# A change to a kernel

A Trainium2 kernel in Tile for eight cores. Each change is traced through the code before it is run; then its result is given, and at the end why.

## The inputs

From the reference program:

~~~python
D_MODEL = 2048
BATCH = 1
SEQ = 256
DEPTH = 1
CHUNK = 64
D_MIX = D_MODEL
HEAD_DIM = 128
LRU_HEADS = 6
D_LRU = LRU_HEADS * HEAD_DIM
CONV_A = 4
LRU_C = 8.0
CONV_GROUPS = 4
D_CONV = CONV_GROUPS * HEAD_DIM
CONV_B = 3
SB_HEADS = 6
D_SB = SB_HEADS * HEAD_DIM
Q_BLOCK = 128
IN_SPLIT_SIZES = (D_LRU, D_LRU, D_CONV, D_CONV, D_CONV, D_SB, D_SB, D_SB)
D_IN = 2 * D_LRU + 3 * D_CONV + 3 * D_SB
N_GROUPS = 4
EXPERTS_PER_GROUP = 8
N_EXPERTS = N_GROUPS * EXPERTS_PER_GROUP
TOP_K = 2
D_EXPERT = 512
ROW_BLOCK = 128
EPS = 1e-6
kernel_name = 'hymba_style_rglru_shortconv_stickbreak_hiermoe'
_drawn_inputs = setup_float32
def setup_float32(seed: int = 0) -> dict:
    key = jax.random.key(0)
    ks = jax.random.split(key, 24)
    f32 = jnp.float32
    nrm = lambda k, shape, sc: jax.random.normal(k, shape, f32) * sc
    u = jax.random.uniform(ks[9], (DEPTH, D_LRU), f32, minval=0.9, maxval=0.999)
    sig = u ** (1.0 / LRU_C)
    lam = jnp.log(sig) - jnp.log1p(-sig)
    return {
        'x': jax.random.normal(ks[0], (BATCH, SEQ, D_MODEL), f32),
        'norm_mix': 1.0 + nrm(ks[1], (DEPTH, D_MODEL), 0.1),
        'w_in': nrm(ks[2], (DEPTH, D_MODEL, D_IN), D_MODEL ** -0.5),
        'conv_a_w': nrm(ks[3], (DEPTH, CONV_A, D_LRU), CONV_A ** -0.5),
        'conv_a_b': nrm(ks[4], (DEPTH, D_LRU), 0.02),
        'lru_wa': nrm(ks[5], (DEPTH, LRU_HEADS, HEAD_DIM, HEAD_DIM), HEAD_DIM ** -0.5),
        'lru_ba': nrm(ks[6], (DEPTH, D_LRU), 0.02),
        'lru_wx': nrm(ks[7], (DEPTH, LRU_HEADS, HEAD_DIM, HEAD_DIM), HEAD_DIM ** -0.5),
        'lru_bx': nrm(ks[8], (DEPTH, D_LRU), 0.02),
        'lru_lam': lam,
        'conv_b_w': nrm(ks[10], (DEPTH, CONV_B, D_CONV), CONV_B ** -0.5),
        'q_norm': 1.0 + nrm(ks[11], (DEPTH, HEAD_DIM), 0.1),
        'k_norm': 1.0 + nrm(ks[12], (DEPTH, HEAD_DIM), 0.1),
        'mix_norm': 1.0 + nrm(ks[13], (DEPTH, D_MIX), 0.1),
        'w_out': nrm(ks[14], (DEPTH, D_MIX, D_MODEL), D_MIX ** -0.5),
        'norm_ffn': 1.0 + nrm(ks[15], (DEPTH, D_MODEL), 0.1),
        'w_router_group': nrm(ks[16], (DEPTH, D_MODEL, N_GROUPS), D_MODEL ** -0.5),
        'b_router_group': nrm(ks[17], (DEPTH, N_GROUPS), 0.01),
        'w_router_expert': nrm(ks[18], (DEPTH, D_MODEL, N_EXPERTS), D_MODEL ** -0.5),
        'b_router_expert': nrm(ks[19], (DEPTH, N_EXPERTS), 0.01),
        'w_gate': nrm(ks[20], (DEPTH, N_EXPERTS, D_MODEL, D_EXPERT), D_MODEL ** -0.5),
        'w_up': nrm(ks[21], (DEPTH, N_EXPERTS, D_MODEL, D_EXPERT), D_MODEL ** -0.5),
        'w_down': nrm(ks[22], (DEPTH, N_EXPERTS, D_EXPERT, D_MODEL), D_EXPERT ** -0.5),
    }
def setup_float32(seed=0):
    import zlib
    import numpy as np
    out = dict(_drawn_inputs(seed))
    spreads = {}
    factors = {'lru_ba': 8.0, 'lru_bx': 8.0, 'b_router_group': 8.0, 'b_router_expert': 4.225}
    for name, (base, spread) in spreads.items():
        noise = np.random.default_rng([zlib.crc32(name.encode()), seed]).standard_normal(out[name].shape)
        drawn = base * np.exp(spread * noise) if base else spread * noise
        out[name] = __import__('jax').numpy.asarray(drawn.astype(out[name].dtype))
    for name, factor in factors.items():
        out[name] = (out[name] * factor).astype(out[name].dtype)
    return out
def setup_inputs():
    return {k: jnp.asarray(v).astype(jnp.bfloat16) for k, v in setup_float32(0).items()}
~~~

## The kernel

This version passes the check below.

~~~python
import numpy as np
import concourse.bass as bass
from concourse import mybir
from concourse.libnrt import PhysicalAddress
from concourse.replica_groups import get_dma_mask_from_physical, logical_to_physical_core_id
BF = mybir.dt.bfloat16
F32 = mybir.dt.float32
F16 = mybir.dt.float16
ACT = mybir.ActivationFunctionType
OP = mybir.AluOpType
AX = mybir.AxisListType
EN = mybir.EngineType
GROUP = [list(range(8))]
D, T, C, CP = 2048, 256, 48, 64
EPS = 1e-6
NEG = -30000.0
def input_shard_spec():
    eight = ("core_a", "core_b", "hbm")
    return {
        "w_gate": (None, eight, None, None),
        "w_up": (None, eight, None, None),
        "w_down": (None, eight, None, None),
        "w_out": (None, None, eight),
        "w_router_group": (None, eight, None),
        "w_router_expert": (None, eight, None),
    }
def kernel(tc, ins, outs):
    nc = tc.nc
    out = outs[0]
    V, S, P, G = nc.vector, nc.scalar, nc.tensor, nc.gpsimd
    def rows(ap, n):
        return ap.rearrange("(a b) -> a b", b=n)
    with tc.sbuf_pool(name="wp", bufs=9) as wp, tc.sbuf_pool(name="cp", bufs=1) as cp, tc.psum_pool(
        name="ps", bufs=4
    ) as ps:
        mxg = tc.sbuf_pool(name="mx", bufs=1)
        mx = tp = mxg.__enter__()
        def wslot(name):
            return wp.tile([128, 8192], BF, name=name, tag="w")
        def psa(shape, dt=F32, name="pa"):
            return ps.tile(shape, dt, name=name, tag="a")
        def psb(shape, dt=F32, name="pb"):
            return ps.tile(shape, dt, name=name, tag="b")
        order = tc.manual_schedule(engines={EN.PE, EN.Activation, EN.DVE, EN.Pool})
        order.__enter__()
        def within(v, hi):
            return nc.s_assert_within(v, 0, hi, skip_runtime_bounds_check_because="the core index is in range(8)")
        role, pids = {}, {}
        for eng, key in ((V, EN.DVE), (P, EN.PE), (G, EN.Pool), (S, EN.Activation)):
            pids[key] = eng.snap(eng.partition_id())
            role[key] = eng.snap(within(2 - pids[key] // 3, 2))
        tc.switch_hint(role, 3, "role")
        idb = cp.tile([128, 128], BF, name="idb")
        idh = cp.tile([128, 128], F16, name="idh")
        idf = cp.tile([128, 128], F32, name="idf")
        xh = wslot("xh")
        xt = xh[:, 0:4096].rearrange("p (t d) -> p t d", t=2)
        hT = xh[:, 4096:8192].bitcast(F16).rearrange("p (k t) -> p k t", k=16)
        for tt in range(2):
            for h in range(2):
                nc.sync.dma_start(out=xt[:, tt, h * 1024 : (h + 1) * 1024], in_=ins["x"][0, tt * 128 : (tt + 1) * 128, h * 1024 : (h + 1) * 1024])
        nm = cp.tile([16, 128], BF, name="nm")
        prm = cp.tile([26, 128], BF, name="prm")
        apid, gpid = pids[EN.Activation], pids[EN.Pool]
        spid = nc.sync.partition_id()
        sa, sb, so_ = spid // 3, spid // 6, (spid % 3) * 256
        offs = [
            so_ - sa * 3072 + sb * 4608 + 3072,
            so_ - sa * 3072 + sb * 4352 + 3840,
            so_ - sa * 1024 + 4608,
        ]
        offs = [within(o, 5376 - 256) for o in offs]
        winA, winB = wslot("winA"), wslot("winB")
        wv = [
            (winA if j < 2 else winB)[:, (j % 2) * 4096 : (j % 2 + 1) * 4096].rearrange("p (k c) -> p k c", k=16)
            for j in range(3)
        ]
        def win(j, h, eng, offs):
            eng.dma_start(
                out=wv[j][:, h * 8 : h * 8 + 8, :],
                in_=ins["w_in"][0, h * 1024 : h * 1024 + 1024, bass.ds(offs[j], 256)].rearrange("(k p) c -> p k c", p=128),
            )
        lw = mx.tile([128, 2, 2, 128], BF, name="lw")
        for j in range(2):
            win(j, 0, nc.sync, offs)
            win(j, 1, nc.sync, offs)
        wrb = mx.tile([128, 2, 36], BF, name="wrb")
        nc.sync.dma_start(out=wrb[:, :, 0:4], in_=ins["w_router_group"][0].rearrange("(p k) f -> p k f", p=128))
        nc.sync.dma_start(out=wrb[:, :, 4:36], in_=ins["w_router_expert"][0].rearrange("(p k) f -> p k f", p=128))
        nfo = mx.tile([128, 2], BF, name="nfo")
        nc.sync.dma_start(out=nfo[:], in_=ins["norm_ffn"][0, bass.ds(spid * 256, 256)].rearrange("(p k) -> p k", p=128))
        brw = cp.tile([1, 36], BF, name="brw")
        nc.sync.dma_start(out=brw[:, 0:4], in_=ins["b_router_group"][0:1, :])
        nc.sync.dma_start(out=brw[:, 4:36], in_=ins["b_router_expert"][0:1, :])
        prf = cp.tile([16, 128], BF, name="prf")
        nc.sync.dma_start(out=prf[:], in_=rows(ins["norm_ffn"][0, :], 128))
        wo = winB[:, 4096:8192].rearrange("p (c f) -> p c f", c=16)
        yg = mx.tile([128, 8, 512], F16, name="yg")
        w_out = ins["w_out"][0].rearrange("(c p) f -> p c f", p=128)
        for h in range(4):
            nc.sync.dma_start(out=wo[:, h * 4 : h * 4 + 4, :], in_=w_out[:, h * 4 : h * 4 + 4, :])
        stream = []
        def paced(o, i):
            ins_ = nc.sync.dma_start(out=o, in_=i)
            stream.append(ins_)
            if len(stream) > 4:
                tc.add_manual_dep(
                    ins_.ins,
                    stream[-5].ins.name,
                    mybir.DependencyInfo(mybir.DependencyClass.Sync, mybir.DependencyReason.DATA),
                    reason="pace",
                )
        gw, uw, dw = [], [], []
        for e in range(4):
            for lst, n in ((gw, "w_gate"), (uw, "w_up")):
                w = wslot(f"{n}{e}")
                wr = w[:].rearrange("p (k f) -> p k f", k=16)
                src = ins[n][0, e].rearrange("(k p) f -> p k f", p=128)
                for c in range(8):
                    paced(wr[:, c * 2 : c * 2 + 2, :], src[:, c * 2 : c * 2 + 2, :])
                lst.append(wr)
        for n in range(4):
            w = wslot(f"w_down{n}")
            wr = w[:].rearrange("p (e k f) -> p e k f", e=4, k=4)
            nh = 2 if n == 3 else 1
            for h in range(nh):
                w_ = 512 // nh
                for e in range(4):
                    src = ins["w_down"][0, e, :, n * 512 + h * w_ : n * 512 + (h + 1) * w_].rearrange("(k p) f -> p k f", p=128)
                    for c in range(2 // nh):
                        k0, k1 = c * 2 * nh, (c + 1) * 2 * nh
                        paced(wr[:, e, k0:k1, h * w_ : (h + 1) * w_], src[:, k0:k1, :])
            dw.append(wr)
        onesb = cp.tile([128, 128], BF, name="onesb")
        nones = cp.tile([128, 128], BF, name="nones")
        epsT = cp.tile([128, 1], F32, name="epsT")
        tiny = cp.tile([128, 1], F32, name="tiny")
        tri = cp.tile([128, 128], BF, name="tri")
        negU = cp.tile([128, 128], BF, name="negU")
        nmT = cp.tile([128, 16], F32, name="nmT")
        ss = cp.tile([128, 2, 2], F32, name="ss")
        rst = cp.tile([128, 2], F32, name="rst")
        xres = mx.tile([128, 2, 256], BF, name="xres")
        xs = yg[:].rearrange("p a b -> p (a b)").rearrange("p (t d) -> p t d", t=2)
        def begin():
            nc.scalar.dma_start(out=nm[:], in_=rows(ins["norm_mix"][0, :], 128))
            S.preload_act_table_set("natural_log_exp_and_others")
            ao_ = (apid % 3) * 256
            nc.scalar.dma_start(out=prm[0:8, :], in_=ins["conv_a_w"][0, :, bass.ds(ao_, 256)].rearrange("k (h c) -> k h c", h=2))
            nc.scalar.dma_start(out=prm[8:10, :], in_=rows(ins["conv_a_b"][0, bass.ds(ao_, 256)], 128))
            G.memset(idh[:], 0.0)
            G.affine_select(out=idh[:], in_=idh[:], pattern=[[-1, 128]], compare_op=OP.not_equal, fill=1.0, base=0, channel_multiplier=1)
            ga_, gb_, go_ = gpid // 3, gpid // 6, (gpid % 3) * 256
            for i, n in enumerate(["lru_lam", "lru_ba", "lru_bx"]):
                nc.gpsimd.dma_start(out=prm[10 + 2 * i : 12 + 2 * i, :], in_=rows(ins[n][0, bass.ds(go_, 256)], 128))
            nc.gpsimd.dma_start(out=prm[16:22, :], in_=ins["conv_b_w"][0, :, bass.ds((gpid // 7) * 256, 256)].rearrange("k (h c) -> k h c", h=2))
            nc.gpsimd.dma_start(out=prm[22:23, :], in_=ins["q_norm"][0:1, :])
            nc.gpsimd.dma_start(out=prm[23:24, :], in_=ins["k_norm"][0:1, :])
            nc.gpsimd.dma_start(out=prm[24:26, :], in_=rows(ins["mix_norm"][0, bass.ds(within(go_ - ga_ * 1280 + gb_ * 2048 + 1280, 2048 - 256), 256)], 128))
            V.memset(onesb[:], 1.0)
            V.memset(nones[:], -1.0)
            V.memset(epsT[:], EPS)
            V.memset(tiny[:], 1e-19)
            V.tensor_copy(idb[:], idh[:])
            V.tensor_copy(idf[:], idh[:])
            G.affine_select(out=tri[:], in_=onesb[:], pattern=[[1, 128]], compare_op=OP.is_gt, fill=0.0, base=0, channel_multiplier=-1)
            G.affine_select(out=negU[:], in_=nones[:], pattern=[[-1, 128]], compare_op=OP.is_ge, fill=0.0, base=0, channel_multiplier=1)
            npT = psa([128, 16], BF, name="nmT_ps")
            P.transpose(npT[:], nm[:], idb[0:16, 0:16])
            V.tensor_copy(nmT[:], npT[:])
            for tt in range(2):
                for h in range(2):
                    S.activation(out=xs[:, tt, h * 1024 : (h + 1) * 1024], in_=xt[:, tt, h * 1024 : (h + 1) * 1024], func=ACT.Square, accum_out=ss[:, tt, h : h + 1])
                V.tensor_tensor(out=ss[:, tt, 0:1], in0=ss[:, tt, 0:1], in1=ss[:, tt, 1:2], op=OP.add)
                S.activation(out=rst[:, tt : tt + 1], in_=ss[:, tt, 0:1], func=ACT.Ln, scale=1.0 / D, bias=epsT[:])
                S.activation(out=rst[:, tt : tt + 1], in_=rst[:, tt : tt + 1], func=ACT.Exp, scale=-0.5)
                V.tensor_scalar(out=xs[:, tt, :], in0=xt[:, tt, :], scalar1=rst[:, tt : tt + 1], scalar2=None, op0=OP.mult)
            for q in range(8):
                tt, kq = q // 4, q % 4
                pt = (psa if q % 2 else psb)([128, 4, 128], F16, name="xT_ps")
                for kk in range(4):
                    P.transpose(pt[:, kk, :], xs[:, tt, (kq * 4 + kk) * 128 : (kq * 4 + kk + 1) * 128], idh[:])
                if q % 4 in (0, 1):
                    V.tensor_tensor(out=hT[:, kq * 4 : kq * 4 + 4, tt * 128 : (tt + 1) * 128], in0=pt[:], in1=nmT[:, kq * 4 : kq * 4 + 4].unsqueeze(2).to_broadcast([128, 4, 128]), op=OP.mult)
                else:
                    for kk in range(4):
                        S.activation(out=hT[:, kq * 4 + kk, tt * 128 : (tt + 1) * 128], in_=pt[:, kk, :], func=ACT.Copy, scale=nmT[:, kq * 4 + kk : kq * 4 + kk + 1])
        yn = mx.tile([128, 2 * T], F16, name="yn")
        def proj_ch(j, h):
            p_ = psb([128, T], name="proj_ps")
            for k in range(16):
                P.matmul(p_[:], lhsT=wv[j][:, k, h * 128 : (h + 1) * 128], rhs=hT[:, k, :], start=(k == 0), stop=(k == 15))
            return p_
        def proj_tok(p_, j, half):
            for tt in range(2):
                for k in range(half * 8, half * 8 + 8):
                    P.matmul(p_[:, tt, :], lhsT=hT[:, k, tt * 128 : (tt + 1) * 128], rhs=wv[j][:, k, :], start=(half == 0 and tt == 0 and k == 0), stop=(half == 1 and tt == 1 and k == 15), skip_group_check=True)
        def ptrans(pool):
            pT = psa([128, 26], BF, name="prmT_ps")
            P.transpose(pT[:], prm[:], idb[0:26, 0:26])
            pr_ = pool.tile([128, 26], F32, name="pr")
            V.tensor_copy(pr_[:], pT[:])
            return pr_
        def ynorm(pool, pr_, src, lny=None):
            ysq = pool.tile([128, 2, T], BF, name="ysq")
            lny = lny or pool.tile([128, 2, T], F32, name="lny")
            yss = [psa([128, T], name="yss_ps") for _ in range(2)]
            for s in range(2):
                S.activation(out=ysq[:, s, :], in_=src[s], func=ACT.Square)
                P.matmul(yss[s][:], lhsT=onesb[:], rhs=ysq[:, s, :], start=True, stop=True)
            for s in range(2):
                S.activation(out=lny[:, s, :], in_=yss[s][:], func=ACT.Ln, scale=1.0 / 128, bias=epsT[:])
                S.activation(out=lny[:, s, :], in_=lny[:, s, :], func=ACT.Exp, scale=-0.5)
                V.scalar_tensor_tensor(out=yn[:, s * T : (s + 1) * T], in0=src[s], scalar=pr_[:, 24 + s : 25 + s], in1=lny[:, s, :], op0=OP.mult, op1=OP.mult)
        begin()
        for arm in tc.Switch(role, 3, "role"):
            with tc.sbuf_pool(name=f"arm{arm}", bufs=1) as ap_:
                def t_(name, dt=F32, shape=(128, 2, T)):
                    return ap_.tile(list(shape), dt, name=name)
                if arm != 1:
                    po = within((gpid % 3) * 256 - (gpid // 3) * 1024 + 4608, 5376 - 256)
                    for h in range(2):
                        win(2, h, nc.gpsimd, {2: po})
                else:
                    hs = gpid % 3
                    for i, n in enumerate(["lru_wa", "lru_wx"]):
                        nc.gpsimd.dma_start(out=lw[:, i, :, :], in_=ins[n][0, bass.ds(within(hs * 2, 4), 2), :, :].rearrange("a i j -> i a j"))
                if arm == 2:
                    q_ps, k_ps, v_ps = (psb([128, 2, T], name="proj_ps") for _ in range(3))
                    ngm = t_("ngm", BF, (128, 128))
                    V.tensor_scalar(out=ngm[:], in0=tri[:], scalar1=-1.0, scalar2=-NEG, op0=OP.add, op1=OP.mult)
                    proj_tok(q_ps, 0, 0)
                    proj_tok(q_ps, 0, 1)
                    for tt in range(2):
                        for k in range(16):
                            P.matmul(k_ps[:, tt, :], lhsT=hT[:, k, tt * 128 : (tt + 1) * 128], rhs=wv[1][:, k, :], start=(tt == 0 and k == 0), stop=(tt == 1 and k == 15), skip_group_check=True)
                    def norm(nme, src, t0, t1):
                        n = t1 - t0
                        v4 = src[:, t0:t1, :].rearrange("p t (h c) -> p (t h) c", h=2)
                        sq = t_(f"{nme}sq{t0}", F32, (128, 2 * n, 128))
                        nr = t_(f"{nme}nr{t0}", F32, (128, n, 2))
                        nf = nr[:].rearrange("p t h -> p (t h)")
                        S.activation(out=sq[:], in_=v4, func=ACT.Square)
                        V.tensor_reduce(out=nf, in_=sq[:], axis=AX.X, op=OP.add)
                        S.activation(out=nr[:], in_=nr[:], func=ACT.Ln, scale=1.0 / 128, bias=epsT[:])
                        S.activation(out=nr[:], in_=nr[:], func=ACT.Exp, scale=-0.5)
                        sc = t_(f"{nme}sc{t0}", F16, (128, 2 * n, 128))
                        if n == 2:
                            V.tensor_tensor(out=sc[:], in0=v4, in1=nf.unsqueeze(2).to_broadcast([128, 4, 128]), op=OP.mult)
                        else:
                            V.tensor_scalar(out=sc[:, 0, :], in0=v4[:, 0, :], scalar1=nf[:, 0:1], scalar2=None, op0=OP.mult)
                            S.activation(out=sc[:, 1, :], in_=v4[:, 1, :], func=ACT.Copy, scale=nf[:, 1:2])
                        return sc
                    def flip(dst, sc, t0):
                        for t in range(sc.shape[1] // 2):
                            for h in range(2):
                                P.transpose(dst[:, h, (t0 + t) * 128 : (t0 + t + 1) * 128], sc[:, t * 2 + h, :], idh[:])
                    qn, kn = t_("qT", F16), t_("kT", F16)
                    qs = norm("q", q_ps, 0, 2)
                    k0 = norm("k", k_ps, 0, 1)
                    pr = ptrans(ap_)
                    gqk = t_("gqk", F32, (128, 1))
                    V.scalar_tensor_tensor(out=gqk[:], in0=pr[:, 22:23], scalar=float(128.0**-0.5), in1=pr[:, 23:24], op0=OP.mult, op1=OP.mult)
                    tq, tk = psa([128, 2, T], F16, name="qT_ps"), psa([128, 2, T], F16, name="kT_ps")
                    flip(tq, qs, 0)
                    V.tensor_scalar(out=qn[:], in0=tq[:], scalar1=gqk[:], scalar2=None, op0=OP.mult)
                    flip(tk, k0, 0)
                    k1 = norm("k", k_ps, 1, 2)
                    proj_tok(v_ps, 2, 0)
                    flip(tk, k1, 1)
                    S.activation(out=kn[:, 0, :], in_=tk[:, 0, :], func=ACT.Copy)
                    V.tensor_copy(kn[:, 1, :], tk[:, 1, :])
                    mm = lambda o, l, r, st=False, sp=False: P.matmul(o, lhsT=l, rhs=r, start=st, stop=sp, skip_group_check=True)
                    Zs, az, L, W = [], [], [], []
                    for h in range(2):
                        Z = psa([128, 384], name="Z_ps")
                        mm(Z[:, 0:128], idb[:], ngm[:], st=True)
                        mm(Z[:, 256:384], idb[:], ngm[:])
                        mm(Z[:, 0:256], kn[:, h, 0:128], qn[:, h, :])
                        mm(Z[:, 256:384], kn[:, h, 128:256], qn[:, h, 128:256])
                        Zs.append(Z)
                        az.append(t_(f"az{h}", F32, (128, 384)))
                        L.append(t_(f"L{h}", F16, (128, 384)))
                        W.append(t_(f"W{h}", F16, (128, 384)))
                    S.activation(out=az[0][:], in_=Zs[0][:], func=ACT.Abs)
                    S.activation(out=az[1][:], in_=Zs[1][:], func=ACT.Abs)
                    proj_tok(v_ps, 2, 1)
                    for h in range(2):
                        S.activation(out=az[h][:], in_=az[h][:], func=ACT.Exp, scale=-1.0)
                        S.activation(out=az[h][:], in_=az[h][:], func=ACT.Ln, bias=1.0)
                        V.scalar_tensor_tensor(out=L[h][:], in0=Zs[h][:], scalar=0.0, in1=az[h][:], op0=OP.max, op1=OP.add)
                    vt = t_("vt", F16)
                    V.tensor_copy(vt[:], v_ps[:])
                    for h in range(2):
                        Z = Zs[h]
                        mm(Z[:, 0:256], negU[:], L[h][:, 0:256])
                        mm(Z[:, 128:256], nones[:], L[h][:, 256:384])
                        mm(Z[:, 256:384], negU[:], L[h][:, 256:384], sp=True)
                        S.activation(out=W[h][:], in_=Z[:], func=ACT.Exp)
                    ysrc = []
                    for h in range(2):
                        yc = psb([128, T], name="yc_ps")
                        mm(yc[:], vt[:, 0, h * 128 : (h + 1) * 128], W[h][:, 0:256], st=True)
                        mm(yc[:, 128:256], vt[:, 1, h * 128 : (h + 1) * 128], W[h][:, 256:384], sp=True)
                        ysrc.append(yc[:])
                    ynorm(ap_, pr, ysrc)
                elif arm == 1:
                    xpad = t_("xpad", F16, (128, 2, 4 + T))
                    V.memset(xpad[:, :, 0:4], 0.0)
                    xa_ps = [proj_ch(0, h) for h in range(2)]
                    pr = ptrans(ap_)
                    col = lambda i: pr[:, i : i + 1]
                    spl, spn, sp8 = t_("spl", F32, (128, 2)), t_("spn", F32, (128, 2)), t_("sp8", F32, (128, 2, 2))
                    lam = pr[:, 10:12]
                    S.activation(out=spl[:], in_=lam, func=ACT.Abs)
                    S.activation(out=spl[:], in_=spl[:], func=ACT.Exp, scale=-1.0)
                    S.activation(out=spl[:], in_=spl[:], func=ACT.Ln, bias=1.0)
                    S.preload_act_table_set("sigmoid_and_others")
                    dg = t_("dg", BF, (128, 4, 2, 128))
                    for k in range(4):
                        for h in range(2):
                            V.tensor_scalar(out=dg[:, k, h, :], in0=idb[:], scalar1=col(2 * k + h), scalar2=None, op0=OP.mult)
                    V.tensor_scalar(out=spn[:], in0=lam, scalar1=-1.0, scalar2=0.0, op0=OP.mult, op1=OP.max)
                    V.tensor_tensor(out=spl[:], in0=spl[:], in1=spn[:], op=OP.add)
                    V.tensor_scalar(out=sp8[:, 0, :], in0=spl[:], scalar1=8.0, scalar2=None, op0=OP.mult)
                    V.tensor_scalar(out=sp8[:, 1, :], in0=spl[:], scalar1=-8.0, scalar2=None, op0=OP.mult)
                    ga_ps = [proj_ch(1, 0)]
                    for h in range(2):
                        V.tensor_copy(xpad[:, h, 4:], xa_ps[h][:])
                    xac, xab = t_("xac"), t_("xab", F16)
                    g2, tg = t_("g2"), t_("tg")
                    r_, i_, th = t_("r_"), t_("i_"), t_("th")
                    cps = []
                    for h in range(2):
                        cps.append(psa([128, T], name="conv_ps"))
                        for k in range(4):
                            P.matmul(cps[h][:], lhsT=dg[:, k, h, :], rhs=xpad[:, h, 1 + k : 1 + k + T], start=(k == 0), stop=(k == 3))
                        S.activation(out=xab[:, h, :], in_=cps[h][:], func=ACT.Identity, bias=col(8 + h))
                    gps = []
                    for h in range(2):
                        gp = psa([128, 2, T], name="gate_ps")
                        for i in range(2):
                            P.matmul(gp[:, i, :], lhsT=lw[:, i, h, :], rhs=xab[:, h, :], start=True, stop=True)
                        gps.append(gp)
                        S.activation(out=r_[:, h, :], in_=gp[:, 0, :], func=ACT.Sigmoid, bias=col(12 + h))
                        S.activation(out=th[:, h, :], in_=r_[:, h, :], func=ACT.Tanh, scale=sp8[:, 0, h : h + 1])
                    ga_ps.append(proj_ch(1, 1))
                    for h in range(2):
                        V.tensor_scalar(out=xac[:, h, :], in0=cps[h][:], scalar1=col(8 + h), scalar2=None, op0=OP.add)
                        S.activation(out=i_[:, h, :], in_=gps[h][:, 1, :], func=ACT.Sigmoid, bias=col(14 + h))
                    for h in range(2):
                        S.activation(out=g2[:, h, :], in_=ga_ps[h][:], func=ACT.Square)
                        V.scalar_tensor_tensor(out=g2[:, h, :], in0=g2[:, h, :], scalar=1.0 / 0.044715, in1=ga_ps[h][:], op0=OP.add, op1=OP.mult)
                    for h in range(2):
                        S.activation(out=tg[:, h, :], in_=g2[:, h, :], func=ACT.Tanh, scale=0.7978845608028654 * 0.044715)
                    S.preload_act_table_set("natural_log_exp_and_others")
                    a_, l1, l2, hh = r_, t_("l1"), th, g2
                    for h in range(2):
                        G.tensor_tensor(out=i_[:, h, :], in0=i_[:, h, :], in1=xac[:, h, :], op=OP.mult)
                        V.scalar_tensor_tensor(out=tg[:, h, :], in0=tg[:, h, :], scalar=1.0, in1=ga_ps[h][:], op0=OP.add, op1=OP.mult)
                    for h in range(2):
                        S.activation(out=l1[:, h, :], in_=th[:, h, :], func=ACT.Ln, scale=2.0, bias=tiny[:])
                        S.activation(out=l2[:, h, :], in_=th[:, h, :], func=ACT.Ln, bias=1.0)
                        V.tensor_tensor(out=l1[:, h, :], in0=l1[:, h, :], in1=l2[:, h, :], op=OP.subtract)
                    for h in range(2):
                        S.activation(out=a_[:, h, :], in_=r_[:, h, :], func=ACT.Exp, scale=sp8[:, 1, h : h + 1])
                        S.activation(out=l1[:, h, :], in_=l1[:, h, :], func=ACT.Exp, scale=0.5)
                        V.tensor_tensor(out=l1[:, h, :], in0=l1[:, h, :], in1=i_[:, h, :], op=OP.mult)
                        V.tensor_tensor_scan(out=hh[:, h, :], data0=a_[:, h, :], data1=l1[:, h, :], initial=0.0, op0=OP.mult, op1=OP.add)
                        V.scalar_tensor_tensor(out=hh[:, h, :], in0=tg[:, h, :], scalar=0.5, in1=hh[:, h, :], op0=OP.mult, op1=OP.mult)
                    ynorm(ap_, pr, [hh[:, 0, :], hh[:, 1, :]], l1)
                else:
                    cg, cpad, ca = t_("cg"), t_("cpad", F32, (128, 2, 2 + T)), t_("ca")
                    V.memset(cpad[:, :, 0:2], 0.0)
                    b_ps = [proj_ch(0, h) for h in range(2)]
                    pr = ptrans(ap_)
                    c_ps = [psa([128, T], name="proj_c") for h in range(2)]
                    for h in range(2):
                        for k in range(16):
                            P.matmul(c_ps[h][:], lhsT=wv[1][:, k, h * 128 : (h + 1) * 128], rhs=hT[:, k, :], start=(k == 0), stop=(k == 15))
                        S.activation(out=cg[:, h, :], in_=c_ps[h][:], func=ACT.Copy)
                    x_ps = [proj_ch(2, h) for h in range(2)]
                    for s in range(2):
                        V.tensor_tensor(out=cpad[:, s, 2:], in0=x_ps[s][:], in1=cg[:, s, :], op=OP.mult)
                        S.activation(out=ca[:, s, :], in_=cpad[:, s, 0:T], func=ACT.Copy, scale=pr[:, 16 + s : 17 + s])
                        for k in range(1, 3):
                            V.scalar_tensor_tensor(out=ca[:, s, :], in0=cpad[:, s, k : k + T], scalar=pr[:, 16 + 2 * k + s : 17 + 2 * k + s], in1=ca[:, s, :], op0=OP.mult, op1=OP.add)
                        V.tensor_tensor(out=ca[:, s, :], in0=ca[:, s, :], in1=b_ps[s][:], op=OP.mult)
                    ynorm(ap_, pr, [ca[:, 0, :], ca[:, 1, :]], cg)
        def exchange(o, i, **pat):
            with tc.collective(replica_groups=GROUP, shared_outs=[o], sems=1) as cc:
                (rv,) = cc.sems
                inc = cc.remote_dma_broadcast_einops(o, i, remote_sem=rv, **pat)
                cc.wait_inc(rv, inc, acquire=[o])
        vpid = nc.vector.partition_id()
        id8 = cp.tile([128, 128], BF, name="id8")
        V.tensor_scalar(out=id8[:], in0=idf[:], scalar1=0.125, scalar2=None, op0=OP.mult)
        sel = cp.tile([128, 16], BF, name="sel")
        with nc.allow_low_precision(reason="0/1 values"):
            V.tensor_reduce(out=sel[:], in_=idf[:].rearrange("p (r a) -> p a r", a=16), axis=AX.X, op=OP.add)
        iot = cp.tile([128, C], F32, name="iot")
        G.iota(iot[:], pattern=[[1, C]], base=0, channel_multiplier=0, allow_small_or_imprecise_dtypes=True)
        Sw = cp.tile([128, 2, 4, CP], BF, name="Sw")
        G.memset(Sw[:], 0.0)
        vpid = pids[EN.DVE]
        V.tensor_copy(xres[:], xt[:, :, bass.ds(vpid * 256, 256)])
        wr = mx.tile([128, 2, 36], F32, name="wr")
        V.tensor_tensor(out=wr[:], in0=wrb[:], in1=nfo[:].unsqueeze(2).to_broadcast([128, 2, 36]), op=OP.mult)
        hid = []
        for e in range(4):
            h = cp.tile([128, 4, CP], BF, name=f"hid{e}")
            G.memset(h[:], 0.0)
            hid.append(h)
        exchange(yg[:], yn[:], repeat="R p f -> S p R f")
        x2f = mx.tile([128, 2, 256], F32, name="x2f")
        x2m = cp.tile([128, 2, 256], BF, name="x2m")
        lgm = cp.tile([128, 2, 37], F32, name="lgm")
        xT2p = psa([128, 4, 128], name="x2T_ps")
        j2 = mx.tile([128, T], F32, name="j2")
        for tt in range(2):
            px = psb([128, 256], name="x2_ps")
            for c in range(16):
                r, s = c // 2, c % 2
                ct = 10 + c if r < 3 else 2 * (r - 3) + s
                P.matmul(px[:], lhsT=yg[:, r, s * T + tt * 128 : s * T + (tt + 1) * 128], rhs=wo[:, ct, :], start=(c == 0), stop=(c == 15))
            V.tensor_tensor(out=x2f[:, tt, :], in0=px[:], in1=xres[:, tt, :], op=OP.add)
            S.activation(out=x2m[:, tt, :], in_=x2f[:, tt, :], func=ACT.Copy)
        for tt in range(2):
            for kk in range(2):
                P.transpose(xT2p[:, tt * 2 + kk, :], x2f[:, tt, :].rearrange("p (c k) -> p k c", k=2)[:, kk, :], idf[:])
            S.activation(out=j2[:], in_=x2f[:, tt, :], func=ACT.Square, accum_out=lgm[:, tt, 36:37])
        x2T = mx.tile([128, 4, 128], F32, name="x2T")
        V.tensor_copy(x2T[:], xT2p[:])
        lp = psa([128, 2, 36], name="lg_ps")
        for tt in range(2):
            for kk in range(2):
                P.matmul(lp[:, tt, :], lhsT=x2T[:, tt * 2 + kk, :], rhs=wr[:, kk, :], start=(kk == 0), stop=(kk == 1))
        V.tensor_copy(lgm[:, :, 0:36], lp[:])
        npF = psa([128, 16], BF, name="nfT_ps")
        P.transpose(npF[:], prf[:], idb[0:16, 0:16])
        nfT = cp.tile([128, 16], F32, name="nfT")
        V.tensor_copy(nfT[:], npF[:])
        bps = psa([128, 36], name="br_ps")
        P.matmul(bps[:], lhsT=onesb[0:1, :], rhs=brw[:], start=True, stop=True)
        brt = cp.tile([128, 36], F32, name="brt")
        V.tensor_copy(brt[:], bps[:])
        x2g = cp.tile([128, 8, 512], BF, name="x2g")
        lgg = cp.tile([128, 8, 74], F32, name="lgg")
        with tc.collective(replica_groups=GROUP, shared_outs=[x2g[:], lgg[:]], sems=2) as cc:
            s0, s1 = cc.sems
            i0 = cc.remote_dma_broadcast_einops(x2g[:], x2m[:].rearrange("p a b -> p (a b)"), remote_sem=s0, repeat="R p f -> S p R f")
            i1 = cc.remote_dma_broadcast_einops(lgg[:], lgm[:].rearrange("p a b -> p (a b)"), remote_sem=s1, repeat="R p f -> S p R f")
            cc.wait_inc(s0, i0, acquire=[x2g[:]])
            cc.wait_inc(s1, i1, acquire=[lgg[:]])
        x2v = x2g[:].rearrange("p r (t f) -> p t r f", t=2)
        lg = cp.tile([128, 2, 37], F32, name="lg")
        V.tensor_reduce(out=lg[:].rearrange("p a b -> p (a b)"), in_=lgg[:].rearrange("p r f -> p f r"), axis=AX.X, op=OP.add)
        rs2 = cp.tile([128, 2], F32, name="rs2")
        S.activation(out=rs2[:], in_=lg[:, :, 36], func=ACT.Ln, scale=1.0 / D, bias=epsT[:])
        S.activation(out=rs2[:], in_=rs2[:], func=ACT.Exp, scale=-0.5)
        lo = cp.tile([128, 2, 36], F32, name="lo")
        for tt in range(2):
            V.scalar_tensor_tensor(out=lo[:, tt, :], in0=lg[:, tt, 0:36], scalar=rs2[:, tt : tt + 1], in1=brt[:], op0=OP.mult, op1=OP.add)
        gm = cp.tile([128, 2], F32, name="gm")
        V.tensor_reduce(out=gm[:], in_=lo[:, :, 0:4], axis=AX.X, op=OP.max)
        gs = cp.tile([128, 2, 4], F32, name="gs")
        V.tensor_tensor(out=gs[:], in0=lo[:, :, 0:4], in1=gm[:].unsqueeze(2).to_broadcast([128, 2, 4]), op=OP.subtract)
        gk = cp.tile([128, 2, 4], F32, name="gk")
        V.tensor_scalar(out=gk[:], in0=gs[:], scalar1=0.0, scalar2=-1.0, op0=OP.is_ge, op1=OP.add)
        S.activation(out=gs[:], in_=gs[:], func=ACT.Exp)
        den = cp.tile([128, 2], F32, name="den")
        V.tensor_reduce(out=den[:], in_=gs[:], axis=AX.X, op=OP.add)
        le = cp.tile([128, 2, 32], F32, name="le")
        for tt in range(2):
            V.scalar_tensor_tensor(
                out=le[:, tt, :].rearrange("p (g e) -> p g e", g=4),
                in0=gk[:, tt, :].unsqueeze(2).to_broadcast([128, 4, 8]),
                scalar=1e30,
                in1=lo[:, tt, 4:36].rearrange("p (g e) -> p g e", g=4),
                op0=OP.mult,
                op1=OP.add,
            )
        m8 = cp.tile([128, 2, 8], F32, name="m8")
        for tt in range(2):
            V.max(out=m8[:, tt, :], in_=le[:, tt, :])
        st = cp.tile([128, 2, 32], F32, name="st")
        V.tensor_tensor(out=st[:], in0=le[:], in1=m8[:, :, 1:2].to_broadcast([128, 2, 32]), op=OP.is_ge)
        V.tensor_tensor(out=le[:], in0=le[:], in1=m8[:, :, 0:1].to_broadcast([128, 2, 32]), op=OP.subtract)
        S.activation(out=le[:], in_=le[:], func=ACT.Exp)
        V.tensor_tensor(out=le[:], in0=le[:], in1=st[:], op=OP.mult)
        e2 = cp.tile([128, 2], F32, name="e2")
        V.tensor_reduce(out=e2[:], in_=le[:], axis=AX.X, op=OP.add)
        V.tensor_tensor(out=e2[:], in0=e2[:], in1=den[:], op=OP.mult)
        V.reciprocal(e2[:], e2[:])
        so = cp.tile([128, 2, 4], F32, name="so")
        V.tensor_copy(so[:], st[:, :, bass.ds(vpid * 4, 4)])
        sob = cp.tile([128, 2, 4], BF, name="sob")
        V.tensor_copy(sob[:], so[:])
        go = cp.tile([128, 2, 4], F32, name="go")
        V.tensor_tensor(out=go[:], in0=le[:, :, bass.ds(vpid * 4, 4)], in1=e2[:].unsqueeze(2).to_broadcast([128, 2, 4]), op=OP.mult)
        pp = psa([128, 2, 4], name="pos_ps")
        P.matmul(pp[:, 0, :], lhsT=tri[:], rhs=sob[:, 0, :], start=True, stop=True)
        P.matmul(pp[:, 1, :], lhsT=tri[:], rhs=sob[:, 1, :], start=True, stop=False)
        P.matmul(pp[:, 1, :], lhsT=onesb[:], rhs=sob[:, 0, :], start=False, stop=True)
        pos = cp.tile([128, 2, 4], F32, name="pos")
        V.scalar_tensor_tensor(out=pos[:], in0=so[:], scalar=-1000.0, in1=pp[:], op0=OP.mult, op1=OP.add)
        V.tensor_scalar(out=pos[:], in0=pos[:], scalar1=1000.0, scalar2=None, op0=OP.add)
        Dg = cp.tile([128, 2, 4, C], BF, name="Dg")
        Sg = cp.tile([128, 2, 4 * C], BF, name="Sg")
        V.tensor_tensor(out=Dg[:].rearrange("p t e c -> p (t e) c"), in0=iot[:].unsqueeze(1).to_broadcast([128, 8, C]), in1=pos[:].rearrange("p t e -> p (t e)").unsqueeze(2).to_broadcast([128, 8, C]), op=OP.subtract)
        for tt in range(2):
            V.tensor_scalar(out=Sg[:, tt, :], in0=Dg[:, tt, :, :].rearrange("p e c -> p (e c)"), scalar1=0.0, scalar2=rs2[:, tt : tt + 1], op0=OP.is_equal, op1=OP.mult)
        mxg.__exit__(None, None, None)
        lateg = tc.sbuf_pool(name="late", bufs=2, reuse_waits="tile")
        lp_ = tp = lateg.__enter__()
        xe = lp_.tile([128, 16, 4 * C], BF, name="xe", bufs=1)
        for k2 in range(8):
            gx = (psa if k2 % 2 else psb)([128, 2, 4 * C], name="gx_ps")
            for kk in range(2):
                k = k2 * 2 + kk
                for tt in range(2):
                    P.matmul(
                        gx[:, kk, :],
                        lhsT=x2g[:, k // 2, tt * 256 + (k % 2) * 128 : tt * 256 + (k % 2) * 128 + 128],
                        rhs=Sg[:, tt, :],
                        start=(tt == 0),
                        stop=(tt == 1),
                    )
            if k2 % 2:
                V.tensor_tensor(out=xe[:, k2 * 2 : k2 * 2 + 2, :], in0=gx[:], in1=nfT[:, k2 * 2 : k2 * 2 + 2].unsqueeze(2).to_broadcast([128, 2, 4 * C]), op=OP.mult)
            else:
                for kk in range(2):
                    S.activation(out=xe[:, k2 * 2 + kk, :], in_=gx[:, kk, :], func=ACT.Copy, scale=nfT[:, k2 * 2 + kk : k2 * 2 + kk + 1])
        S.preload_act_table_set("silu_and_others")
        for e in range(4):
            h = hid[e]
            gu = psb([128, 8, C], name="gu_ps")
            for half, wt in ((0, gw[e]), (1, uw[e])):
                for k in range(16):
                    for m in range(4):
                        P.matmul(
                            gu[:, half * 4 + m, :],
                            lhsT=wt[:, k, m * 128 : (m + 1) * 128],
                            rhs=xe[:, k, e * C : (e + 1) * C],
                            start=(half == 0 and k == 0 and m == 0),
                            stop=(half == 1 and k == 15),
                            skip_group_check=True,
                        )
            sg = tp.tile([128, 4, C], F32, name="sg", tag="sg")
            S.activation(out=sg[:], in_=gu[:, 0:4, :], func=ACT.Silu)
            V.tensor_tensor(out=h[:, :, 0:C], in0=sg[:], in1=gu[:, 4:8, :], op=OP.mult)
            if e == 1:
                V.scalar_tensor_tensor(out=Sw[:, :, :, 0:C], in0=Dg[:], scalar=0.0, in1=go[:].unsqueeze(3).to_broadcast([128, 2, 4, C]), op0=OP.is_equal, op1=OP.mult)
            if e == 2:
                pw = psa([128, 4, 128], BF, name="pw_ps")
                for pair in range(2):
                    for tt in range(2):
                        P.transpose(pw[:, pair * 2 + tt, :], Sw[:, tt, pair * 2 : pair * 2 + 2, :].rearrange("p e c -> p (e c)"), idb[:])
                Pw = cp.tile([128, 4, 128], BF, name="Pw")
                V.tensor_copy(Pw[:], pw[:])
        chunks = [(0, 0, 512), (1, 0, 512), (2, 0, 512), (3, 0, 256), (3, 256, 256)]
        last = len(chunks) - 1
        def produce(i):
            n, c0, w = chunks[i]
            yr = tp.tile([128, 2, w], BF, name="yr", tag="yr")
            for pair in range(2):
                od = psb([128, w], name="od_ps")
                for hk in range(4):
                    for j in range(2):
                        e = pair * 2 + j
                        P.matmul(od[64 * j : 64 * j + 64, :], lhsT=hid[e][:, hk, :], rhs=dw[n][:, e, hk, c0 : c0 + w], start=(hk == 0), stop=(hk == 3))
                if pair == 0:
                    V.tensor_copy(yr[:, pair, :], od[:])
                else:
                    S.copy(yr[:, pair, :], od[:])
            part = tp.tile([128, 2, w], BF, name="part", tag="part")
            for tt in range(2):
                pc = psa([128, w], name="pc_ps")
                r0 = n * 2 + c0 // 256
                P.matmul(pc[:], lhsT=id8[:], rhs=x2v[:, tt, r0 : r0 + w // 256, :], start=True, stop=False)
                for pair in range(2):
                    P.matmul(pc[:], lhsT=Pw[:, pair * 2 + tt, :], rhs=yr[:, pair, :], start=False, stop=(pair == 1))
                if tt == 0:
                    V.tensor_copy(part[:, tt, :], pc[:])
                else:
                    S.copy(part[:, tt, :], pc[:])
            return part
        def total(i, rcv):
            w = chunks[i][2]
            fin = tp.tile([16, 2, w], BF, name="fin", tag="fin")
            for tt in range(2):
                pf = psa([16, w], name="pf_ps")
                P.matmul(pf[:], lhsT=sel[:], rhs=rcv[:, tt, :], start=True, stop=True)
                if tt == 0:
                    V.tensor_copy(fin[:, tt, :], pf[:])
                else:
                    S.copy(fin[:, tt, :], pf[:])
            return fin
        rcvs = [lp_.tile([128, 2, w], BF, name=f"rcv{i}", bufs=1) for i, (_, _, w) in enumerate(chunks)]
        obs = [lp_.tile([128, 2, w], BF, name=f"ob{i}", bufs=1) for i, (_, _, w) in enumerate(chunks)]
        for t in obs:
            G.memset(t[:], 0.0)
        with tc.collective(replica_groups=GROUP, shared_outs=[t[:] for t in rcvs + obs], sems=2 * len(chunks)) as cc:
            sems = cc.sems
            def scatter(i, part):
                return cc.remote_dma_broadcast_einops(rcvs[i][:], part[:], remote_sem=sems[2 * i], rearrange="R (S a) t f -> S (R a) t f")
            def gather(i):
                fin = total(i, rcvs[i])
                for arm in tc.SwitchCoreId([EN.Pool], n=128):
                    r = arm.logical % 8
                    to = PhysicalAddress.from_phys(logical_to_physical_core_id(arm.logical - r))
                    mask = get_dma_mask_from_physical(arm.pa.phys, to.phys)
                    cc.remote_dma(
                        obs[i][r * 16 : r * 16 + 16],
                        fin[:],
                        remote_sem=sems[2 * i + 1],
                        pid=to.pnc,
                        routing_id=to.rid,
                        dma_engine_mask=mask,
                    )
                    if r == 0:
                        inc = sum(get_dma_mask_from_physical(logical_to_physical_core_id(arm.logical + p), to.phys).bit_count() for p in range(8))
                        cc.wait_inc(sems[2 * i + 1], inc, acquire=[obs[i][:]])
            def store(i, inc):
                n, c0, w = chunks[i]
                nc.sync.dma_start(out=out[0, :, n * 512 + c0 : n * 512 + c0 + w].rearrange("(t p) f -> p t f", p=128), in_=obs[i][:])
            si, gi = {}, {}
            for i in range(last + 1):
                part = produce(i)
                si[i] = scatter(i, part)
                if i > 0:
                    cc.wait_inc(sems[2 * i - 2], si[i - 1], acquire=[rcvs[i - 1][:]])
                    gi[i - 1] = gather(i - 1)
                if i > 1:
                    store(i - 2, gi[i - 2])
            cc.wait_inc(sems[2 * last], si[last], acquire=[rcvs[last][:]])
            gi[last] = gather(last)
            store(last - 1, gi[last - 1])
            store(last, gi[last])
        lateg.__exit__(None, None, None)
        order.__exit__(None, None, None)
~~~

## The check

Each version is built for the chip and then run in the instruction-level simulator with its race detector on. The run must end, and the outputs must be finite and agree with the reference within bounds. A version can fail by a data race, a semaphore race, a deadlock, NaN or inf, wrong values, a read of memory that it has not written, or a refusal by the build. The simulator fills memory that was never written with NaN and refuses most reads of bytes that still belong to an earlier tile. Tile gives a tile its slot at its first write; tiles of one tag take their slots in the order in which the code first writes them, while other ready work may be reordered; a deadlock over slots is found when the kernel is built.

## Change 1, to the kernel above

~~~diff
--- before.py
+++ after.py
@@ -560,31 +560,41 @@
                 V.tensor_copy(Pw[:], pw[:])
         chunks = [(0, 0, 512), (1, 0, 512), (2, 0, 512), (3, 0, 256), (3, 256, 256)]
         last = len(chunks) - 1
+        def down(i, pair):
+            n, c0, w = chunks[i]
+            yr = tp.tile([128, w], BF, name=f"yr{pair}", tag=f"yr{pair}")
+            od = psb([128, w], name="od_ps")
+            for j in range(2):
+                e = pair * 2 + j
+                for hk in range(4):
+                    P.matmul(od[64 * j : 64 * j + 64, :], lhsT=hid[e][:, hk, :], rhs=dw[n][:, e, hk, c0 : c0 + w], start=(hk == 0), stop=(hk == 3), skip_group_check=True)
+            if pair == 0 or i == last:
+                V.tensor_copy(yr[:], od[:])
+            else:
+                S.copy(yr[:], od[:])
+            return yr
+        def combine(i, pcs, pair, yr, stop):
+            for tt in range(2):
+                P.matmul(pcs[tt][:], lhsT=Pw[:, pair * 2 + tt, :], rhs=yr[:], start=False, stop=stop)
+        def residual(i):
+            n, c0, w = chunks[i]
+            pcs = [psa([128, w], name="pc_ps") for _ in range(2)]
+            for tt in range(2):
+                r0 = n * 2 + c0 // 256
+                P.matmul(pcs[tt][:], lhsT=id8[:], rhs=x2v[:, tt, r0 : r0 + w // 256, :], start=True, stop=False)
+            return pcs
+        def leave(i, pcs):
+            part = tp.tile([128, 2, chunks[i][2]], BF, name=f"part{i}", bufs=1)
+            V.tensor_copy(part[:, 0, :], pcs[0][:])
+            S.copy(part[:, 1, :], pcs[1][:])
+            return part
         def produce(i):
-            n, c0, w = chunks[i]
-            yr = tp.tile([128, 2, w], BF, name="yr", tag="yr")
-            for pair in range(2):
-                od = psb([128, w], name="od_ps")
-                for hk in range(4):
-                    for j in range(2):
-                        e = pair * 2 + j
-                        P.matmul(od[64 * j : 64 * j + 64, :], lhsT=hid[e][:, hk, :], rhs=dw[n][:, e, hk, c0 : c0 + w], start=(hk == 0), stop=(hk == 3))
-                if pair == 0:
-                    V.tensor_copy(yr[:, pair, :], od[:])
-                else:
-                    S.copy(yr[:, pair, :], od[:])
-            part = tp.tile([128, 2, w], BF, name="part", tag="part")
-            for tt in range(2):
-                pc = psa([128, w], name="pc_ps")
-                r0 = n * 2 + c0 // 256
-                P.matmul(pc[:], lhsT=id8[:], rhs=x2v[:, tt, r0 : r0 + w // 256, :], start=True, stop=False)
-                for pair in range(2):
-                    P.matmul(pc[:], lhsT=Pw[:, pair * 2 + tt, :], rhs=yr[:, pair, :], start=False, stop=(pair == 1))
-                if tt == 0:
-                    V.tensor_copy(part[:, tt, :], pc[:])
-                else:
-                    S.copy(part[:, tt, :], pc[:])
-            return part
+            y0 = down(i, 0)
+            pcs = residual(i)
+            y1 = down(i, 1)
+            combine(i, pcs, 0, y0, False)
+            combine(i, pcs, 1, y1, True)
+            return leave(i, pcs)
         def total(i, rcv):
             w = chunks[i][2]
             fin = tp.tile([16, 2, w], BF, name="fin", tag="fin")
@@ -602,8 +612,16 @@
             G.memset(t[:], 0.0)
         with tc.collective(replica_groups=GROUP, shared_outs=[t[:] for t in rcvs + obs], sems=2 * len(chunks)) as cc:
             sems = cc.sems
-            def scatter(i, part):
-                return cc.remote_dma_broadcast_einops(rcvs[i][:], part[:], remote_sem=sems[2 * i], rearrange="R (S a) t f -> S (R a) t f")
+            def scatter(i, part, after=None):
+                inc = cc.remote_dma_broadcast_einops(rcvs[i][:], part[:], remote_sem=sems[2 * i], rearrange="R (S a) t f -> S (R a) t f")
+                if after is not None:
+                    tc.add_manual_dep(
+                        cc.last_trigger.ins,
+                        after.ins.name,
+                        mybir.DependencyInfo(mybir.DependencyClass.Sync, mybir.DependencyReason.DATA),
+                        reason="behind the weights",
+                    )
+                cc.wait_inc(sems[2 * i], inc, acquire=[rcvs[i][:]])
             def gather(i):
                 fin = total(i, rcvs[i])
                 for arm in tc.SwitchCoreId([EN.Pool], n=128):
@@ -621,21 +639,25 @@
                     if r == 0:
                         inc = sum(get_dma_mask_from_physical(logical_to_physical_core_id(arm.logical + p), to.phys).bit_count() for p in range(8))
                         cc.wait_inc(sems[2 * i + 1], inc, acquire=[obs[i][:]])
-            def store(i, inc):
+            def store(i):
                 n, c0, w = chunks[i]
                 nc.sync.dma_start(out=out[0, :, n * 512 + c0 : n * 512 + c0 + w].rearrange("(t p) f -> p t f", p=128), in_=obs[i][:])
-            si, gi = {}, {}
-            for i in range(last + 1):
-                part = produce(i)
-                si[i] = scatter(i, part)
-                if i > 0:
-                    cc.wait_inc(sems[2 * i - 2], si[i - 1], acquire=[rcvs[i - 1][:]])
-                    gi[i - 1] = gather(i - 1)
-                if i > 1:
-                    store(i - 2, gi[i - 2])
-            cc.wait_inc(sems[2 * last], si[last], acquire=[rcvs[last][:]])
-            gi[last] = gather(last)
-            store(last - 1, gi[last - 1])
-            store(last, gi[last])
+            late = stream[-5]
+            scatter(0, produce(0))
+            part1 = produce(1)
+            gather(0)
+            store(0)
+            scatter(1, part1, late)
+            scatter(2, produce(2), late)
+            scatter(3, produce(3), late)
+            y0 = down(last, 0)
+            pcs = residual(last)
+            combine(last, pcs, 0, y0, False)
+            y1 = down(last, 1)
+            combine(last, pcs, 1, y1, True)
+            scatter(last, leave(last, pcs), late)
+            for i in range(1, last + 1):
+                gather(i)
+                store(i)
         lateg.__exit__(None, None, None)
         order.__exit__(None, None, None)
~~~

### Trace

1. Hunks in order.
 - Hunk 1 replaces the body of `produce` with `down`, `combine`, `residual` and `leave`. The old `yr` `[128, 2, w]`, tag "yr", becomes `yr0` and `yr1` `[128, w]`, two slots each. The old `part`, tag "part" with two slots, becomes `part{i}` with `bufs=1`. The matmul loops over `j` and `hk` swap. PSUM tags "a" and "b" are used.
 - Hunk 2: `scatter` gains `after`, a manual dependency on `cc.last_trigger`, and its own `wait_inc` on `sems[2 * i]`.
 - Hunk 3: `store` loses an unused argument, and the driver loop is written out with `late = stream[-5]`.

2. `down`, accumulation. For `j=0` the output is `od[0:64, :]`, and `hk` runs 0 to 3 with `start` at 0 and `stop` at 3. For `j=1` it is `od[64:128, :]`. Does the second `start` clear the first group's bits? The Trainium skill's PSUM page gives the zero region as the bank times the 32-partition quadrants written. Quadrants 0 and 1 are disjoint from 2 and 3, and the first group is finished by then. The sums stand.

3. `combine` and `residual`. Each `pcs[tt]` is its own "a" tile, so each has its own bank. `residual` writes with `start=True, stop=False`, and both `combine` calls add with `start=False`. In every call order `residual` is written before the first `combine`, on the same engine. For i=0 the PE sequence is od pair 0, two residuals, od pair 1, then four combines, with `stop` on the last pair. For the last chunk `combine` with `y0` comes before `down(last, 1)`; the group stays open while another bank is written, which clears nothing in `pcs`. Shapes: `Pw` slice `[128, 128]`, `yr` `[128, w]`, output `[128, w]`; w is 512 or 256, at most one bank. Values agree with the old form.

4. Copies. `V.tensor_copy(yr[:], od[:])` and `S.copy` read PSUM and write bf16 SBUF; both engines may read PSUM. `part{i}` is written in both halves, index 0 by V and 1 by S, before `scatter` reads it. No byte is read unwritten.

5. PSUM slots, four per tag. Tag "b": two `od` tiles per chunk, each freed by its copy. Tag "a": `produce(0)` takes two, `produce(1)` two more, and `gather(0)` then wants two `pf`. Those wait for the chunk 0 `pcs`, whose readers are in `leave(0)`, earlier in V and S program order. Chunks 2, 3 and last each take two whose previous owners have already been copied out. Nothing waits on later code.

6. `yr0` over the trips: chunks 0 and 1 fill two slots; chunk 2 needs chunk 0's combines, which are earlier on PE. Chunk 4 needs chunk 2's, also earlier. `fin` has two slots and five uses; the third, in `gather(2)`, waits for the `gather(0)` send, which precedes it. No cycle appears.

7. Weights order. Does the dependency on `late` close a loop? The last weight tile has `nh = 2`, giving 2 × 4 × 1 = 8 pieces, so `stream[-5]` is h=0, e=3. Its tile is the fifteenth "w" tile of nine slots: after `xh, winA, winB, gw0, uw0, gw1`, it takes `gw1`'s slot, free after expert 1's matmuls. That is long before `scatter(1)`. The argument order matches `paced`, with the later instruction first. The paced loads come before `store(0)` in code on SP. No loop closes.

8. Semaphores. Each chunk keeps its own pair, `sems[2 * i]` and `sems[2 * i + 1]`. The `wait_inc` on the scatter semaphore now follows its trigger directly. Each core sends scatter i before waiting for it, and no core needs a later step of another one to send. The `gather` wait sits in the `r == 0` arm as before, and senders do not wait on the receiver there. The old calls `cc.wait_inc(sems[2 * i - 2], ...)` are all replaced by the wait inside `scatter`, before every `gather(i)`. How `cc.last_trigger` is defined is not printed.

9. Space. Does `bufs=1` per `part{i}` fit? The name acts as the tag, since `rcv{i}` with `bufs=1` must already keep five live tiles. New late pool in bytes per partition:
 - `xe` 16 × 192 × 2 = 6144
 - `sg` 2 × 768 = 1536
 - `yr0` and `yr1` 4 × 1024 = 4096
 - parts 4 × 2048 + 1024 = 9216
 - `fin` 2 × 2048 = 4096
 - `rcvs` 9216 and `obs` 9216
 Sum 43520. Before, parts took 4096, giving 38400.

10. The `wp` pool is 9 × 16384 = 147456. The `cp` pool, padded to 32 bytes:
 - `idb, idh, idf, nm, prm` 1536; `brw` 96; `prf, onesb, nones, tri, negU` 1280; `epsT, tiny, ss, rst` 128; `nmT` 64: running 3104
 - `id8` 256, `sel` 32, `iot` 192, `Sw` 1024, `hid` 4 × 512: running 6656
 - `x2m` 1024, `lgm` 320, `nfT` 64, `brt` 160, `x2g` 8192, `lgg` 2368: running 18784
 - `lg` 320, `rs2` 32, `lo` 288, `gm, gs, gk, den` 128, `le` 256, `m8` 64, `st` 256, `e2, so, sob, go, pos` 160: running 20288
 - `Dg` 768, `Sg` 768, `Pw` 1024: 22848
 The `mx` pool is left before `late` is entered, so it does not add.

11. Totals. Before: 147456 + 22848 + 38400 = 208704. After: 213824. The Trainium skill's SBUF page leaves 224 KiB less 16 KiB of descriptor scratch, which is 212992. The earlier total fits with 4288 to spare; the new one is 832 over. Without padding `cp` shrinks by about 300, and the excess remains above 500. The growth of 5120 exceeds the former slack. The page writes the usable size as about 208 KiB, so the margin depends on how exact that figure is.

12. Weighing. Accumulation, slots, waits and the weights dependency all close on printed lines. The remaining fault is the sum in step 11: `part = tp.tile(..., name=f"part{i}", bufs=1)` turns two slots into five and carries the total past the usable partition. A space refusal would come at build, ahead of any run. The forecast is a refusal for lack of SBUF, with moderate certainty because the excess is under 1 KiB; should the builder's limit be slightly larger, the version is expected to pass.

Verdict before the run: the build refuses it (chance of passing: 42 in 100).

### Result

The version passed the check.

## Why change 1 passed

A near version was refused by the build:

~~~text
ValueError: Not enough space for pool "late" with 43.5 kb per partition, max_allocated=0 in MemoryType.SB. There was 41.53125 kb per partition left
Pool allocated at kernel.py:566
~~~

From that version to this one:

~~~diff
--- before.py
+++ after.py
@@ -598,5 +598,5 @@
         def total(i, rcv):
             w = chunks[i][2]
-            fin = tp.tile([16, 2, w], BF, name=f"fin{i}", bufs=1)
+            fin = tp.tile([16, 2, w], BF, name="fin", tag="fin")
             for tt in range(2):
                 pf = psa([16, w], name="pf_ps")
~~~

The tightest place is the space of pool "late". `name=f"part{i}", bufs=1` keeps five parts live where the passing kernel kept two slots of tag "part".

`chunks` has three widths of 512 and two of 256, so one set of five `[128, 2, w]` bf16 tiles takes 3 × 2048 + 2 × 1024 = 8192 bytes per partition. Pool "late" then holds:
- `xe` 6144, `sg` 1536
- `yr0` and `yr1` 4096
- parts, `rcvs` and `obs`, 8192 each
- `fin` 4096

The sum is 40448 bytes, 39.5 KiB. The message gives 41.53125 kb left, 42528 bytes, so 2080 bytes remain.

The line that keeps it so is `fin = tp.tile([16, 2, w], BF, name="fin", tag="fin")`, which reuses its tag's two slots. The near version gave each chunk its own `fin` with `bufs=1`. That costs 8192 instead of 4096, and the total becomes 44544 bytes, exactly the 43.5 kb refused. A `fin` tile has 16 partitions, yet its bytes count on every partition: the count matches the message only that way.

The deciding rule, that a pool must fit in what is left of the partition, comes from the message. The reuse is safe because the third `fin` waits only for the `gather(0)` send, which precedes it in the code.

On a chip. No chip run of this version is shown, and a pass in the simulator leaves that open.

The trace in hindsight. Step 9 went wrong: "parts 4 × 2048 + 1024 = 9216", used again for `rcvs` and `obs`. It assumed four wide chunks and one narrow one without reading the widths in `chunks = [(0, 0, 512), (1, 0, 512), (2, 0, 512), (3, 0, 256), (3, 256, 256)]`. Each set is 8192, so the pool is 40448 and not 43520.

Step 11 inherits this. By its own other figures the total is 210752, which is 2240 under 212992. The growth is 4096, not 5120, and the earlier late pool was 36352, not 38400. The excess of 832 bytes in step 11, on which step 12 forecasts a refusal, therefore does not exist. The sum in step 10, set against the page's about 208 KiB, leaves about 42688 bytes where the message says 42528.

Step 8 treats `cc.wait_inc` as a wait placed after the trigger. It only declares a count, and the later readers of the acquired `rcvs[i]` wait for it. Its conclusion still holds, since `gather(i)` reads that buffer.

To carry over. When a change gives each loop trip its own tile with `bufs=1`, add the bytes from the printed width of every trip and compare that sum with the space left; a margin of a few KiB can turn on one misread width.
